# A change to a kernel

A Trainium2 kernel in Tile. Each change is traced through the code before it is run; then its result is given, and at the end why.

## The inputs

From the reference program:

~~~python
D_MODEL = 1024
BATCH = 1
SEQ = 512
DEPTH = 1
GRID_W = 64
CTX_LEN = 256
EPS = 1e-6
N_MOD = 6
SSD_EXPAND = 2
D_SSD = SSD_EXPAND * D_MODEL
SSD_HEADDIM = 64
SSD_HEADS = D_SSD // SSD_HEADDIM
SSD_GROUPS = 4
SSD_HPG = SSD_HEADS // SSD_GROUPS
SSD_STATE = 128
SSD_CONV = 3
SSD_CHUNK = 128
D_BC = SSD_GROUPS * SSD_STATE
D_XBC = D_SSD + 2 * D_BC
DT_MIN = 1e-3
DT_MAX = 1e-1
ATT_HEADS = 16
ATT_KV_HEADS = 4
ATT_GROUP = ATT_HEADS // ATT_KV_HEADS
ATT_HEADDIM = 64
WINDOW = 128
ATT_BLOCK = 128
D_Q = ATT_HEADS * ATT_HEADDIM
D_KV = ATT_KV_HEADS * ATT_HEADDIM
ROPE_BASE = 10000.0
D_FF = 2816
FFN_CONV = 3
N_BRANCH = 2
Z0 = 0
XBC0 = Z0 + D_SSD
DT0 = XBC0 + D_XBC
Q0 = DT0 + 2 * SSD_HEADS
K0 = Q0 + D_Q
V0 = K0 + D_KV
G0 = V0 + D_KV
D_IN = G0 + N_BRANCH * D_MODEL
CHUNK = 64
MEM_LEN = 256
NEG = -1e30
FOX_HEAD_DIM = 64
D_FOX = 3 * D_MODEL // 4
FOX_HEADS = D_FOX // FOX_HEAD_DIM
Q_BLOCK = 128
D_S5 = 3 * D_MODEL // 4
S5_GROUP = 16
S5_GROUPS = D_S5 // S5_GROUP
def setup_inputs(seed=0):
    out = dict(first_inputs(seed))
    for name, value in second_inputs(seed + 1).items():
        if name != "x":
            out[name + "_2"] = value
    return out
def setup_inputs(seed=0):
    import zlib
    import numpy as np
    out = dict(_drawn_inputs(seed))
    spreads = {}
    factors = {'ctx': 3.76,
     'b_mod': 5.101,
     'norm1_g': 4.253,
     'norm2_g': 3.496,
     'ssd_conv_b': 8.0,
     'ssd_d': 51.156,
     'ssd_norm_g': 6.457,
     'att_sink': 8.0,
     'ffn_conv_b': 8.0,
     'g_norm_2': 8.0,
     'g_mem_norm_2': 8.0,
     'g_final_2': 8.349,
     'b_merge_2': 41.701,
     'lam_re_2': 64.0,
     'lam_im_2': 64.0,
     'log_step_2': 62.712,
     's5_b_re_2': 64.0,
     's5_b_im_2': 64.0,
     's5_c_re_2': 64.0,
     's5_c_im_2': 64.0,
     'b_glu_2': 64.0}
    for name, (base, spread) in spreads.items():
        noise = np.random.default_rng([zlib.crc32(name.encode()), seed]).standard_normal(out[name].shape)
        drawn = base * np.exp(spread * noise) if base else spread * noise
        out[name] = __import__('jax').numpy.asarray(drawn.astype(out[name].dtype))
    for name, factor in factors.items():
        out[name] = (out[name] * factor).astype(out[name].dtype)
    return out
~~~

## The kernel

This version passes the check below. Parts that the changes do not touch are left out, as marked.

~~~python
from contextlib import ExitStack
import numpy as np
import concourse.bass as bass
import concourse.tile as tile
from concourse import mybir
F32 = mybir.dt.float32
F32R = mybir.dt.float32r
BF16 = mybir.dt.bfloat16
AF = mybir.ActivationFunctionType
ALU = mybir.AluOpType
AX = mybir.AxisListType
PSUM = bass.MemoryType.PSUM
DRAM = bass.MemoryType.DRAM
P = 128
L = 512
LC = 256
LT = LC + L
KD = 8
EPS = 1e-6
TWO_PI = float(2.0 * np.pi)
MAGIC = 12582912.0
COL_NAMES = [
# ... lines 23 to 29 left out
COL_OFF = {}
# ... lines 31 to 34 left out
NCOL = _o
T_XBC, T_DT, T_Q, T_K, T_Z, T_G = 0, 24, 25, 33, 35, 51
N_TA = 67
U_Q, U_K, U_FL, U_GF, U_U, U_GS, U_QM, U_GM, U_GL = 0, 6, 12, 13, 19, 25, 31, 35, 39
N_TB = 63
S5_ORDER = np.arange(768).reshape(6, 8, 16).transpose(0, 2, 1).reshape(-1)
def _fm(v):
    return np.ascontiguousarray(np.asarray(v).reshape(-1, P).T)
def _wtiles(w):
    k, m = w.shape
    return w.reshape(k // P, P, m // P, P).transpose(2, 1, 0, 3)
def _wrows(w, width):
    k, m = w.shape
    return w.reshape(k // P, P, m // width, width).transpose(2, 1, 0, 3)
def lay_out(d):
# ... lines 50 to 61 left out
    cols["dtb"] = np.tile(d["ssd_dt_bias"][0].reshape(64), 2)[:, None]
    cols["alog"] = np.tile(d["ssd_a_log"][0].reshape(64), 2)[:, None]
    cols["dskip"] = _fm(np.repeat(d["ssd_d"][0], 64))
    cols["ssdg"] = _fm(d["ssd_norm_g"][0])
    cols["sink"] = np.tile(d["att_sink"][0][None], (P, 1))
# ... lines 67 to 109 left out
    def dup(t):
        return np.concatenate([t, t], axis=0)
    lr = dup(d["lam_re_2"][0].T)
    li = dup(d["lam_im_2"][0].T)
    ls = np.tile(d["log_step_2"][0][None], (P, 1))
# ... lines 115 to 129 left out
    sgn = np.tile(np.concatenate([-np.ones(16), np.ones(16)]), 2)[:, None]
    cos = np.tile(np.cos(ang), (2, 1))
    sin = np.tile(np.sin(ang) * sgn, (2, 1))
# ... lines 133 to 135 left out
def emit(ctx, tc, A, out, dbg=None):
    nc = tc.nc
    dbg = dbg or {}
    def pool(name, bufs=1, **kw):
        return tc.tile_pool(name=name, bufs=bufs, reuse_waits="tile", **kw) if "space" not in kw else \
            tc.tile_pool(name=name, bufs=bufs, **kw)
    cst = ctx.enter_context(pool("cst"))
    wp = ctx.enter_context(pool("wp"))
    banks = {}
    def set_banks(n):
        if banks:
            banks["s"].close()
        banks["s"], banks["n"] = ExitStack(), n
        banks["p"] = banks["s"].enter_context(tc.tile_pool(name=f"pd{n}", bufs=1, space=PSUM, side="right",
                                                           reuse_waits="tile"))
    set_banks(3)
    ctx.callback(lambda: banks["s"].close())
    V, S, G, T, DMA, QS = nc.vector, nc.scalar, nc.gpsimd, nc.tensor, nc.sync, nc.gpsimd
    def act(o, i, f, **kw):
        S.activation(o, i, f, **kw)
    def tt(o, a, b, op, eng=V):
        eng.tensor_tensor(o, a, b, op=op)
    def stt(o, a, s, b, op0, op1):
        V.scalar_tensor_tensor(o, a, s, b, op0=op0, op1=op1)
    def f(ap):
        return ap.bitcast(F32)
    MUL, ADD, SUB, MAX, MIN = ALU.mult, ALU.add, ALU.subtract, ALU.max, ALU.min
    cols = cst.tile([P, NCOL], F32, name="cols")
    DMA.dma_start(out=cols, in_=A["cols"])
    def col(n, i=0, w=1):
        o = COL_OFF[n][0] + i
        return cols[:, o:o + w]
    cs_t = cst.tile([P, 576], F32, name="cs_t")
# ... lines 169 to 171 left out
    cbf = cst.tile([P, 384], BF16, name="cbf")
# ... lines 173 to 175 left out
    sel = cst.tile([P, 64], F32R, name="sel")
    V.tensor_copy(sel, cs_t[:, 512:576])
    def bank(name="d"):
        return banks["p"].tile([P, 512], F32, tag="d", name=name, bufs=banks["n"])
    def load_w(src, n=1024):
        raw = wp.tile([P, 1024], F32, tag="raw", name="raw", bufs=3)
        hi = wp.tile([P, 1024], F32R, tag="whi", name="whi", bufs=2)
        lo = wp.tile([P, 1024], F32R, tag="wlo", name="wlo", bufs=2)
        DMA.dma_start(out=raw[:, :n], in_=src)
        act(hi[:, :n], raw[:, :n], AF.Copy)
        tt(lo[:, :n], raw[:, :n], f(hi[:, :n]), SUB)
        return hi, lo
    def mm3(ps, wh, wl, ah, al, first, last):
        T.matmul(ps, lhsT=wh, rhs=ah, start=first, stop=False)
        T.matmul(ps, lhsT=wh, rhs=al, start=False, stop=False)
        T.matmul(ps, lhsT=wl, rhs=ah, start=False, stop=last)
    def dense(src, kts, acts, outs, k0=0, kall=None):
        kall = kall or kts
        done = 0
        while done < kts:
            n = min(8, kts - done)
            hi, lo = load_w(src[:, done * P:(done + n) * P], n * P)
            for j in range(n):
                k = k0 + done + j
                for (ah, al), ps in zip(acts, outs):
                    mm3(ps, hi[:, j * P:(j + 1) * P], lo[:, j * P:(j + 1) * P],
                        ah(k), al(k), k == 0, k == kall - 1)
            done += n
    def flat(ap):
        return ap.rearrange("p k m -> p (k m)")
    def split(hi, lo, v):
        act(hi, v, AF.Copy)
        tt(lo, v, f(hi), SUB)
    def tok_ms(pl, pst, acc, n, dim, nm):
        nt = n // P
        ps = pst("cs")
        for t in range(nt):
            T.matmul(ps[:, t:t + 1], lhsT=acc[:, t * P:(t + 1) * P], rhs=ones[:, 0:1], start=True, stop=True)
        v = pl.tile([P, nt], F32, tag=f"rv{nm}", name=f"rv{nm}")
        V.tensor_scalar(v, ps[:, 0:nt], 1.0 / dim, EPS, op0=MUL, op1=ADD)
        return v
    def rsqrt(v):
        act(v, v, AF.Sqrt)
        V.reciprocal(v, v)
    def to_rows(pl, pst, r, n, nm, tag=None, bufs=1):
        pb = pst("bc")
        for t in range(n // P):
            T.matmul(pb[:, t * P:(t + 1) * P], lhsT=r[:, t:t + 1].to_broadcast([P, P]), rhs=ident,
                     start=True, stop=True)
        o = pl.tile([P, n], F32, tag=tag or f"rb{nm}", name=f"rb{nm}", bufs=bufs)
        act(o, pb[:, 0:n], AF.Copy)
        return o
    def colsum_rstd(pl, pst, acc, n, dim, nm, **kw):
        v = tok_ms(pl, pst, acc, n, dim, nm)
        rsqrt(v)
        return to_rows(pl, pst, v, n, nm, **kw)
    def sumsq(pl, src, n, nm, tag=None, bufs=2):
        acc = pl.tile([P, n], F32, tag=tag or f"sa{nm}", name=f"sa{nm}", bufs=bufs if tag else 1)
        act(acc, src(0), AF.Square)
        for k in range(1, KD):
            sq = pl.tile([P, n], F32, tag=tag or f"sq{nm}", name=f"sq{nm}", bufs=bufs)
            act(sq, src(k), AF.Square)
            tt(acc, acc, sq, ADD)
        return acc
    def modulated(pl, x, hi, lo, gain, shift, n, tag, bufs):
        v = pl.tile([P, n], F32, tag=tag, name="mv", bufs=bufs)
        V.tensor_scalar(v, x, gain, shift, op0=MUL, op1=ADD)
        split(hi, lo, v)
    def dump(name, ap, idx=None):
        if name in dbg:
            dst = dbg[name]
            DMA.dma_start(out=dst if idx is None else dst[idx], in_=ap)
    modx = cst.tile([P, 6, 8], F32, name="modx")
    b1 = ExitStack()
    pb1 = b1.enter_context(pool("pb1"))
    hl = pb1.tile([P, 2, KD, L], F32R, name="hl")
    hc = pb1.tile([P, 2, KD, LC], F32R, tag="hcy", name="hc")
    p1 = pb1.tile([P, KD, L], F32, name="p1")
    modc = pb1.tile([P, 2, 8], F32, name="modc")
    csil = cst.tile([P, 8, 32], F32, name="csil")
    V.memset(csil, 0.0)
    cc = pb1.tile([P, 8, 2], F32, name="cc")
    DMA.dma_start(out=cc, in_=A["cc"])
    act(csil[:, :, 0:2], cc, AF.Silu)
    def mod_steps(r, src, step=2):
# ... lines 261 to 268 left out
        sb = cst.tile([P, 256], F32, tag="modsb", name="modsb")
# ... lines 270 to 279 left out
    def mod_raw(r):
        def src(k):
            raw = wp.tile([P, 1024], F32, tag="raw", name="raw", bufs=3)
            DMA.dma_start(out=raw, in_=A["w_mod"][k * P:(k + 1) * P, r * 1024:(r + 1) * 1024])
            return raw
        return src
    def run(steps):
        for _ in steps:
            pass
    g1 = cst.tile([P, 8], F32, name="g1")
    g1c = cst.tile([P, 8], F32, name="g1c")
    g2 = cst.tile([P, 8], F32, name="g2")
    with pool("pin") as pin, tc.tile_pool(name="pn", bufs=1, space=PSUM, reuse_waits="tile") as pn:
        def pnb(name="n"):
            return pn.tile([P, 512], F32, tag="n", name=name, bufs=2)
        ct = pin.tile([P, KD, LC], F32, name="ct")
        xt = pin.tile([P, KD, L], F32, name="xt")
# ... lines 297 to 299 left out
        def mod_pair(r):
            w = {}
            def src(k):
                if k % 2 == 0:
                    w[0] = pin.tile([P, 2, 1024], F32, tag="wm", name="wm", bufs=4)
                    DMA.dma_start(out=w[0], in_=A["w_mod"][k * P:(k + 2) * P, r * 1024:(r + 1) * 1024]
                                  .rearrange("(k p) m -> p k m", p=P))
                return w[0][:, k % 2]
            return src
# ... lines 309 to 319 left out
        for k in range(KD):
            v = pin.tile([P, LC], F32, tag="mvc", name="mvc", bufs=2)
# ... lines 322 to 327 left out
    dump("hl", hl.rearrange("p a k t -> p (a k t)").bitcast(F32))
    def proj(t, both):
        a = bank("pl")
        if both:
            c = bank("pc")
            dense(flat(A["w_ta"][t]), KD, [actl, actc], [a, c[:, 0:LC]])
            return a, c[:, 0:LC]
        dense(flat(A["w_ta"][t]), KD, [actl], [a])
        return a
    def conv(pl, ps, n, w0, w1, w2, b, o, tag):
        t = pl.tile([P, n], F32, tag=tag, name=tag, bufs=2 if n == L else 1)
        act(t, ps, AF.Identity, scale=w1, bias=b)
        stt(t[:, 1:n], ps[:, 0:n - 1], w0, t[:, 1:n], MUL, ADD)
        stt(t[:, 0:n - 1], ps[:, 1:n], w2, t[:, 0:n - 1], MUL, ADD)
        act(o, t, AF.Silu)
    def v3(ap, c):
        return ap.rearrange("p (c l) -> p c l", c=c)
    pss = ExitStack()
    ro = pss.enter_context(pool("rowsout"))
    ps = pss.enter_context(tc.tile_pool(name="pss", bufs=1, space=PSUM, reuse_waits="tile"))
    def psb():
        return ps.tile([P, 512], F32, tag="b", name="b", bufs=2)
    def pst(name="t"):
        return ps.tile([P, 512], F32, tag="t", name=name, bufs=2)
    ar = ro.tile([P, L], F32R, name="ar")
    er = ro.tile([P, L], F32R, name="er")
    dwt = ro.tile([P, 6, P], F32, name="dwt")
    tdec = ro.tile([P, 64, 4], F32, name="tdec")
    ssq = pb1.tile([P, L], F32, name="ssq")
    with pool("rows") as rp:
        pl_, pc_ = proj(T_DT, True)
        v = rp.tile([P, LT], F32, name="v")
        act(v[:, 0:LC], pc_, AF.Identity, bias=col("dtb"))
        act(v[:, LC:LT], pl_, AF.Identity, bias=col("dtb"))
        e = rp.tile([P, LT], F32, name="e")
# ... lines 363 to 365 left out
        dtv = rp.tile([P, LT], F32, name="dtv")
        stt(dtv, v, 0.0, e, MAX, ADD)
        ea = rp.tile([P, 1], F32, name="ea")
# ... lines 369 to 371 left out
        mres = rp.tile([P, LT], F32, name="mres")
# ... lines 373 to 377 left out
        cum = rp.tile([P, LT], F32, name="cum")
# ... lines 379 to 382 left out
        dw = rp.tile([P, LT], F32, name="dw")
        V.tensor_copy(dw[0:64], dtv[0:64])
        for q0, fwd in ((64, True), (96, False)):
            r_ = slice(q0, q0 + 32)
            end = LC - 1 if fwd else 0
            tt(dw[r_, 0:LC], cum[r_, end:end + 1].to_broadcast([32, LC]), cum[r_, 0:LC], SUB)
            c3 = v3(cum[r_, LC:LT], 4)
            end = P - 1 if fwd else 0
            tt(v3(dw[r_, LC:LT], 4), c3[:, :, end:end + 1].to_broadcast([32, 4, P]), c3, SUB)
        act(dw[64:128], dw[64:128], AF.Exp)
# ... lines 393 to 398 left out
        al = rp.tile([P, L], F32, name="al")
        act(al, la[:, LC:LT], AF.Exp)
        tt(al, al, mres[:, LC:LT], MUL, eng=G)
        ec = rp.tile([P, L], F32, name="ec")
        act(ec, cum[:, LC:LT], AF.Exp)
        tmp = rp.tile([P, L], F32R, name="tmp")
# ... lines 405 to 408 left out
        tot = rp.tile([64, 4], F32, name="tot")
# ... lines 410 to 412 left out
        rr = rp.tile([64, 64, 4], F32, name="rr")
        tt(rr, ident[0:64, 0:64].unsqueeze(2).to_broadcast([64, 64, 4]),
           tot.unsqueeze(1).to_broadcast([64, 64, 4]), MUL)
        pt = pst("tdec")
        T.matmul(pt[:, 0:256], lhsT=ones[0:64, :], rhs=rr.rearrange("p a c -> p (a c)"), start=True, stop=True)
        act(tdec, pt[:, 0:256].rearrange("p (a c) -> p a c", a=64), AF.Copy)
    sp = pss.enter_context(pool("ssd"))
    dump("dwt", dwt.rearrange("p a b -> p (a b)"))
    def cw(t):
        return col("cw0", t), col("cw1", t), col("cw2", t), col("cb", t)
    def to_tm(srcs, dst):
        for d0, blocks in srcs:
            pt = pst("xT")
            n = len(blocks)
            for c, b in enumerate(blocks):
                T.transpose(pt[:, c * P:(c + 1) * P], b, ident)
            act(dst[:, d0:d0 + n], v3(pt[:, 0:n * P], n), AF.Copy)
    def both(t, tag, bufs, tm, tmbufs):
        a, c = proj(t, True)
        xc = sp.tile([P, LC], F32, tag="xc", name="xc")
        conv(sp, c, LC, *cw(t), xc, "cvc")
        x = sp.tile([P, L], F32, tag=tag, name=tag, bufs=bufs)
        conv(sp, a, L, *cw(t), x, "cv")
        xt_ = sp.tile([P, 6, P], F32, tag=tm, name=tm, bufs=tmbufs)
        to_tm([(0, [xc[:, j * P:(j + 1) * P] for j in range(2)]),
               (2, [x[:, j * P:(j + 1) * P] for j in range(4)])], xt_)
        return x, xt_
    grp = {}
    def ssd_group(g):
        bl, btm = both(16 + g, "bl", 2, "btm", 2)
        t = 20 + g
        a = proj(t, False)
        cl = sp.tile([P, L], F32, tag="cl", name="cl", bufs=2)
        conv(sp, a, L, *cw(t), cl, "cv")
        cbt = sp.tile([P, L], F32, tag="cbt", name="cbt", bufs=2)
        pt = pst("cb")
        for c in range(4):
            T.matmul(pt[:, c * P:(c + 1) * P], lhsT=bl[:, c * P:(c + 1) * P], rhs=cl[:, c * P:(c + 1) * P],
                     start=True, stop=True)
        act(cbt, pt, AF.Copy)
        grp[g] = (btm, cl, cbt)
    ORDER = ((2, 3, 4), (5, 4, 3))
    pend = {}
    def ssd_in(kt):
        g = kt // 4
        if kt % 4 == 0:
            ssd_group(g)
        btm = grp[g][0]
        xs, xtm = both(kt, "xs", 3, "xtm", 2)
        hin = []
        for d in range(2):
            xw = sp.tile([P, 6, P], F32, tag="xw", name="xw", bufs=2)
            w0 = 64 + d * 32 + 2 * kt
            for c0, c1 in ((0, 5),) if d == 0 else ((0, 2), (3, 6)):
                tt(xw[:, c0:c1].rearrange("p c (h e) -> p c h e", h=2),
                   xtm[:, c0:c1].rearrange("p c (h e) -> p c h e", h=2),
                   dwt[:, c0:c1, w0:w0 + 2].unsqueeze(3).to_broadcast([P, c1 - c0, 2, 64]), MUL,
                   eng=V)
            pst_ = pst("st")
            for n in range(4):
                cs = (0, 1) if n == 0 else (ORDER[d][n - 1],)
                for x, c in enumerate(cs):
                    T.matmul(pst_[:, n * P:(n + 1) * P], lhsT=btm[:, c], rhs=xw[:, c],
                             start=(x == 0), stop=(x == len(cs) - 1))
            hst = sp.tile([P, 4, P], F32, tag="hst", name="hst", bufs=4)
            dec = tdec[:, d * 32 + 2 * kt:d * 32 + 2 * kt + 2]
            act(hst[:, 0], pst_[:, 0:P], AF.Copy)
            for n in range(1, 4):
                for j in range(2):
                    e_ = slice(64 * j, 64 * j + 64)
                    stt(hst[:, n, e_], hst[:, n - 1, e_], dec[:, j, n:n + 1], pst_[:, n * P + 64 * j:n * P + 64 * j + 64],
                        MUL, ADD)
            hin.append(hst)
        a = proj(T_Z + kt, False)
        zs = sp.tile([P, L], F32, tag="zs", name="zs", bufs=2)
        act(zs, a, AF.Silu)
        pend[kt] = (xs, xtm, hin, zs)
    yh, yl = {}, {}
    def ssd_heads(kt):
        xs, xtm, hin, zs = pend.pop(kt)
        btm, cl, cbt = grp[kt // 4]
        mh, cf = {}, {}
        for j in range(2):
            h = 2 * kt + j
            es = []
            for d in range(2):
                r = 32 * d + h
                pa = psb()
                T.matmul(pa, lhsT=sel[:, r:r + 1].to_broadcast([P, P]), rhs=ar, start=True, stop=True)
                inj = sp.tile([P, 4, P], F32, tag="inj", name="inj", bufs=2)
                for c in range(4):
                    act(inj[:, c], ident, AF.Copy, scale=dwt[:, 2 + c, r:r + 1])
                e_ = sp.tile([P, L], F32, tag="es", name="es", bufs=3)
                i2 = inj.rearrange("p c l -> p (c l)")
                if d == 0:
                    V.tensor_tensor_scan(e_, pa, i2, 0.0, op0=MUL, op1=ADD)
                else:
                    V.tensor_tensor_scan(e_[:, ::-1], pa[:, ::-1], i2[:, ::-1], 0.0, op0=MUL, op1=ADD)
                es.append(e_)
                pe = psb()
                T.matmul(pe, lhsT=sel[:, r:r + 1].to_broadcast([P, P]), rhs=er, start=True, stop=True)
                cf[j, d] = sp.tile([P, L], F32, tag="cf", name="cf", bufs=4)
                tt(cf[j, d], pe, cl, MUL)
            m = sp.tile([P, L], F32, tag="mh", name="mh", bufs=2)
            tt(m, es[0], es[1], ADD)
            tt(m, m, cbt, MUL)
            mh[j] = m
        py = ps.tile([P, 512], F32, tag="y", name="y", bufs=1)
        for c in range(4):
            sl = slice(c * P, (c + 1) * P)
            for step in range(3):
                for j in range(2):
                    fs_ = slice(64 * j, 64 * j + 64)
                    if step == 0:
                        lt, rh = xtm[:, 2 + c, fs_], mh[j][:, sl]
                    else:
                        n = c if step == 1 else 3 - c
                        lt, rh = hin[step - 1][:, n, fs_], cf[j, step - 1][:, sl]
                    T.matmul(py[64 * j:64 * j + 64, sl], lhsT=lt, rhs=rh, start=(step == 0), stop=(step == 2))
        stt(xs, xs, col("dskip", kt), py, MUL, ADD)
        dump("y", xs, kt)
        tt(xs, xs, zs, MUL)
        if kt == 0:
            act(ssq, xs, AF.Square)
        else:
            sq = sp.tile([P, L], F32, tag="cv", name="sq", bufs=2)
            act(sq, xs, AF.Square)
            tt(ssq, ssq, sq, ADD, eng=G)
        yh[kt] = sp.tile([P, L], F32R, tag="yh", name="yh", bufs=5)
        yl[kt] = sp.tile([P, L], F32R, tag="yl", name="yl", bufs=5)
        act(yh[kt], xs, AF.Copy, scale=col("ssdg", kt))
        stt(yl[kt], xs, col("ssdg", kt), f(yh[kt]), MUL, SUB)
    def ssd_out(g):
        for mp in range(4):
            hi, lo = load_w(A["w_os"][g, mp].rearrange("p a k m -> p (a k m)"))
            for m2 in range(2):
                m = 2 * mp + m2
                po = bank("po")
                for k in range(4):
                    o = (m2 * 4 + k) * P
                    mm3(po, hi[:, o:o + P], lo[:, o:o + P], yh[4 * g + k], yl[4 * g + k], k == 0, k == 3)
                if g == 0:
                    act(p1[:, m], po, AF.Copy)
                else:
                    tt(p1[:, m], p1[:, m], po, ADD)
    ssd_in(0)
    for kt in range(16):
        if kt < 15:
            ssd_in(kt + 1)
        if kt % 4 == 0 and kt:
            ssd_out(kt // 4 - 1)
        ssd_heads(kt)
    for r in (2, 3):
        run(mod_steps(r, mod_raw(r)))
    ssd_out(3)
    pss.close()
    pat = ExitStack()
    ap_ = pat.enter_context(pool("att"))
    p2 = ap_.tile([P, KD, L], F32, name="p2")
    yab = ap_.tile([P, 2, 4, L], F32R, name="yab")
    psa = ExitStack()
    qp = psa.enter_context(pool("attw"))
    set_banks(2)
    psa.callback(lambda: set_banks(3))
    ps = psa.enter_context(tc.tile_pool(name="psa", bufs=1, space=PSUM, reuse_waits="tile"))
    kx = qp.tile([P, 4, 2, LT], F32R, name="kx")
    vx = qp.tile([P, 6, 256], F32, name="vx")
    rope = qp.tile([P, 2, L], F32, name="rope")
    DMA.dma_start(out=rope, in_=A["rope"].rearrange("p (a t) -> p a t", a=2))
    SWAP = [(j + 16) % 32 for j in range(32)]
    def pst(name="t"):
        return ps.tile([P, 512], F32, tag="t", name=name, bufs=2)
    def roped(u, o):
        sw = qp.tile([P, L], F32, tag="sw", name="sw")
        V.stream_shuffle(sw, u, SWAP)
        tt(o, u, rope[:, 0], MUL, eng=G)
        tt(sw, sw, rope[:, 1], MUL)
        tt(o, o, sw, ADD)
    ry = colsum_rstd(qp, pst, ssq, L, 2048.0, "y")
    for i in range(2):
        a, c = proj(T_K + i, True)
        kk = qp.tile([P, LT], F32, tag="kk", name="kk", bufs=1)
        act(kk[:, 0:LC], c, AF.Copy)
        u = qp.tile([P, L], F32, tag="u", name="u")
# ... lines 597 to 605 left out
    def proj_tm(toks, wv, o):
        for t, (ah, al_) in enumerate(toks):
            pv = bank("pv")
            for k in range(KD):
                w_h, w_l = wv[k // 4]
                wsl = slice((k % 4) * 256, (k % 4) * 256 + 256)
                T.matmul(pv[:, 0:256], lhsT=ah(k), rhs=w_h[:, wsl], start=(k == 0), stop=False)
                T.matmul(pv[:, 0:256], lhsT=al_(k), rhs=w_h[:, wsl], start=False, stop=False)
                T.matmul(pv[:, 0:256], lhsT=ah(k), rhs=w_l[:, wsl], start=False, stop=(k == KD - 1))
            act(o[t], pv[:, 0:256], AF.Copy)
    def tok(h, t):
        return (lambda k: h[:, 0, k, t * P:(t + 1) * P], lambda k: h[:, 1, k, t * P:(t + 1) * P])
    wv = [load_w(A["w_v"][:, 4 * i:4 * i + 4].rearrange("p k m -> p (k m)")) for i in range(2)]
    proj_tm([tok(hc, t) for t in range(2)] + [tok(hl, t) for t in range(4)], wv, [vx[:, t] for t in range(6)])
    yaa = pb1.tile([P, 2, 4, L], F32R, tag="hcy", name="yaa")
    def softmax_rows(srcs, sink, pl, width, bufs):
        n = len(srcs)
        nm = pl.tile([P, 4], F32, tag="nm", name="nm", bufs=4)
        sm = pl.tile([P, 4], F32, tag="sm", name="sm", bufs=4)
        res = []
        for j, mk in enumerate(srcs):
            src = mk()
            V.tensor_reduce(nm[:, j:j + 1], src, axis=AX.X, op=MAX)
            if sink is None:
                V.tensor_scalar(nm[:, j:j + 1], nm[:, j:j + 1], -1.0, None, op0=MUL)
            else:
                V.tensor_scalar(nm[:, j:j + 1], nm[:, j:j + 1], sink, -1.0, op0=MAX, op1=MUL)
            w = src.shape[1]
            p = pl.tile([P, width], F32, tag="p", name="p", bufs=bufs)
            act(p[:, 0:w], src, AF.Exp, bias=nm[:, j:j + 1], accum_out=sm[:, j:j + 1])
            res.append(p[:, 0:w])
        if sink is not None:
            es = pl.tile([P, 4], F32, tag="es", name="es", bufs=2)
            act(es[:, 0:n], nm[:, 0:n], AF.Exp, bias=sink)
            tt(sm[:, 0:n], sm[:, 0:n], es[:, 0:n], ADD)
        V.reciprocal(sm[:, 0:n], sm[:, 0:n])
        for j in range(n):
            V.tensor_scalar(res[j], res[j], sm[:, j:j + 1], None, op0=MUL)
        return res
    def transposed(blocks, pl, nb, bufs):
        o = pl.tile([P, nb, P], F32, tag="pt", name="pt", bufs=bufs)
        for b0 in range(0, len(blocks), 4):
            bs = blocks[b0:b0 + 4]
            pt = pst("pT")
            for j, b in enumerate(bs):
                T.transpose(pt[:, j * P:(j + 1) * P], b, ident)
            act(o[:, b0:b0 + len(bs)], v3(pt[:, 0:len(bs) * P], len(bs)), AF.Copy)
        return o
    def split_heads(pl, r):
        qq = pl.tile([P, 2, L], F32R, tag="qq", name="qq", bufs=2)
        act(qq[0:64, 0], r[0:64], AF.Copy)
        act(qq[64:128, 1], r[64:128], AF.Copy)
        tt(qq[64:128, 0], r[0:64], f(qq[0:64, 0]), SUB)
        tt(qq[0:64, 1], r[64:128], f(qq[64:128, 1]), SUB)
        return qq
    def window(n):
        if n == 0:
            return [(0, 0, 512)], {0: 256, 1: 384}, (0, 512)
        if n == 3:
            return [(0, 0, 256), (256, 512, 256)], {2: 256, 3: 384}, (0, 512)
        return ([(256, 0, 256), (512, 256 + (n - 1) * P, 384)],
                {n - 1 + j: 512 + j * P for j in range(3)}, (256, 896))
    qs = {}
    def att_q(i):
        a = proj(T_Q + i, False)
        u = qp.tile([P, L], F32, tag="u", name="u")
        act(u, a, AF.Copy, scale=0.125)
        r = qp.tile([P, L], F32, tag="r", name="r")
        roped(u, r)
        qs[i] = split_heads(qp, r)
    def att(i):
        kv = i // 2
        qq = qs.pop(i)
        py = ps.tile([P, 512], F32, tag="y", name="y", bufs=1)
        def score(n, hh):
            if n in (0, 3):
                sc = ps.tile([P, 512], F32, tag="s1", name="s1", bufs=1)
            else:
                sc = ps.tile([P, 1024], F32, tag="s2", name="s2", bufs=1)
# ... lines 685 to 695 left out
        for ns in ((0, 1), (3, 2)):
            pts = {}
            for hh in range(2):
                pr = softmax_rows([lambda n=n: score(n, hh) for n in ns], col("sink", 2 * i + hh), qp, 640, 4)
                for x, n in enumerate(ns):
                    nb = 5 if n in (1, 2) else 4
                    pts[n, hh] = transposed([pr[x][:, c * P:(c + 1) * P] for c in range(nb)], qp, 5, 4)
            for n in ns:
                kbs = [0, 1] + [2 + j for j in (n - 1, n, n + 1) if 0 <= j < 4]
                for x, kb in enumerate(kbs):
                    for hh in range(2):
                        T.matmul(py[64 * hh:64 * hh + 64, n * P:(n + 1) * P],
                                 lhsT=vx[:, kb, kv * 64:kv * 64 + 64], rhs=pts[n, hh][:, x],
                                 start=(x == 0), stop=(x == len(kbs) - 1))
        ya = yaa if i < 4 else yab
        act(ya[:, 0, i % 4], py, AF.Copy)
        tt(ya[:, 1, i % 4], py, f(ya[:, 0, i % 4]), SUB)
    def half_proj(w, ya, consume):
        for mp in range(4):
            hi, lo = load_w(w[mp].rearrange("p a k m -> p (a k m)"))
            for m2 in range(2):
                po = bank("po")
                for k in range(4):
                    o = (m2 * 4 + k) * P
                    mm3(po, hi[:, o:o + P], lo[:, o:o + P], ya[:, 0, k], ya[:, 1, k], k == 0, k == 3)
                consume(2 * mp + m2, po)
            yield
    def gate_ssd(m):
        a = proj(T_G + m, False)
        t = qp.tile([P, L], F32, tag="u", name="tg")
        act(t, a, AF.Tanh, scale=0.5)
        tt(p1[:, m], p1[:, m], ry, MUL, eng=G)
        stt(p1[:, m], t, 1.0, p1[:, m], ADD, MUL)
# ... lines 729 to 743 left out
    pxs = ExitStack()
    px = pxs.enter_context(pool("px", side="right"))
    pkv = pxs.enter_context(pool("pkv", side="right"))
    x1 = px.tile([P, KD, L], F32, tag="px", name="x1")
    mk = [pkv.tile([P, 2, 256], F32R, tag=f"mk{h}", name=f"mk{h}") for h in range(4)]
    mvx = pkv.tile([P, 2, 512], F32, name="mvx")
    DMA.dma_start(out=x1, in_=A["xT"])
    mgs = ExitStack()
    mp_ = mgs.enter_context(pool("mrg"))
    mgh = mp_.tile([P, KD, L], F32R, name="mgh")
    mgl = mp_.tile([P, KD, L], F32R, name="mgl")
    def att_half(m, po):
        a = proj(T_G + 8 + m, False)
        t = mp_.tile([P, L], F32, tag="tg", name="tg", bufs=3)
        act(t, a, AF.Tanh, scale=0.5)
        tt(p2[:, m], p2[:, m], po, ADD)
        stt(p2[:, m], t, 1.0, p2[:, m], ADD, MUL)
        tt(p1[:, m], p1[:, m], p2[:, m], ADD)
        act(mgh[:, m], p1[:, m], AF.Copy, scale=0.5)
        stt(mgl[:, m], p1[:, m], 0.5, f(mgh[:, m]), MUL, SUB)
    run(half_proj(A["w_oa"][1], yab, att_half))
    actm = (lambda k: mgh[:, k], lambda k: mgl[:, k])
    acc = mp_.tile([P, L], F32, name="accf")
    for m in range(KD):
# ... lines 768 to 772 left out
        else:
            sq = mp_.tile([P, L], F32, tag="tg", name="sqf", bufs=3)
# ... lines 775 to 777 left out
    rf_ = pkv.tile([P, 4], F32, name="rf")
# ... lines 779 to 788 left out
    def s5_operators(so, pso):
        n_s = [0]
        def sm(shape=(48,), dt=F32, tag=None):
            n_s[0] += 1
            nm = f"sm{n_s[0]}"
            return so.tile([P] + list(shape), dt, tag=tag or nm, name=nm)
# ... lines 795 to 801 left out
        def ts(o, a, s1, op0):
            V.tensor_scalar(o, a, s1, None, op0=op0)
        def frac(x, k):
            ts(k, x, MAGIC, ADD)
            ts(k, k, MAGIC, SUB)
            tt(x, x, k, SUB)
        inv = 1.0 / (2.0 * np.pi)
        def cut(v):
            m, e_ = np.frexp(v)
            return float(np.ldexp(np.round(m * 4096.0) / 4096.0, e_))
        c1 = cut(inv)
        c2_ = cut(inv - c1)
# ... lines 814 to 839 left out
        def b3(ap, n):
            return ap.unsqueeze(2).to_broadcast([P, 48, n])
# ... lines 842 to 905 left out
        def op_maps(q):
            gs_ = slice(8 * q, 8 * q + 8)
            bc_ = so.tile([P, 4, P], F32, tag="bc_", name="bc_")
            DMA.dma_start(out=bc_, in_=A["s5p"][:, 144:].rearrange("p (a n) -> p a n", a=4)[:, :, P * q:P * q + P])
            def w4(n, k):
                return bc_[:, n].rearrange("p (g c) -> p g c", g=8).unsqueeze(2).to_broadcast([P, 8, k, 16])
            bm = so.tile([P, 8, 8, 16], F32, tag="bm", name="bm")
            cm = so.tile([P, 8, 9, 16], F32, tag="cm", name="cm")
            x_ = so.tile([P, 8, 9, 16], F32, tag="x_", name="x_")
# ... lines 915 to 917 left out
            x_ = so.tile([P, 8, 9, 16], F32, tag="x_", name="x_")
# ... lines 919 to 923 left out
        def op_mm(q):
            bm, cm = maps.pop(q)
            w1 = so.tile([P, 8, 9, 16], F32, tag="x_", name="w1o").rearrange("p g k c -> p (g k c)")[:, 0:1024] \
                .rearrange("p (g n) -> p g n", g=8)
            for hf_ in range(2):
                pt = pso.tile([P, 512], F32, tag="o5", name="o5")
# ... lines 930 to 934 left out
            pk = pso.tile([P, 512], F32, tag="o5", name="k5")
# ... lines 936 to 941 left out
            ks = so.tile([P, 2, 256], F32, tag="ks", name="ks")
# ... lines 943 to 947 left out
        def op_rot(q):
            gs_ = slice(8 * q, 8 * q + 8)
            e3 = so.tile([P, 3, 8, 64], F32, tag="e3", name="e3o")
            G.memset(e3[:, 0, :, 0:1], 1.0)
            G.memset(e3[:, 1, :, 0:1], 0.0)
            x_ = so.tile([P, 2, 8, 32], F32, tag="xe", name="xe")
# ... lines 954 to 974 left out
    so = ExitStack()
    spool = so.enter_context(pool("s5o", side="right"))
    fs = ExitStack()
    fd = fs.enter_context(pool("ffnd"))
    fu_s = ExitStack()
    fu = fu_s.enter_context(pool("ffnu"))
    hf = fu.tile([P, 2, KD, L], F32R, name="hf")
    def ft(nm):
        return fu.tile([P, L], F32, tag="ft", name=nm, bufs=6)
    rb = to_rows(fu, bank, rf_, L, "f", tag="ft", bufs=6)
    for k in range(KD):
        t = ft("mt")
        tt(t, x1[:, k], rb, MUL, eng=G if k % 2 else V)
        act(t, t, AF.Identity, scale=g2[:, k:k + 1], bias=modx[:, 3, k:k + 1])
        split(hf[:, 0, k], hf[:, 1, k], t)
    run(mod_steps(5, mod_raw(5)))
    actf = (lambda k: hf[:, 0, k], lambda k: hf[:, 1, k])
    def conv_raw(pa, t, o):
        act(o, pa, AF.Identity, scale=col("fw1", t), bias=col("fb", t))
        stt(o[:, 1:L], pa[:, 0:L - 1], col("fw0", t), o[:, 1:L], MUL, ADD)
        stt(o[:, 0:L - 1], pa[:, 1:L], col("fw2", t), o[:, 0:L - 1], MUL, ADD)
    ps5_s = ExitStack()
    s5_steps = s5_operators(spool, ps5_s.enter_context(tc.tile_pool(name="ps5o", bufs=1, space=PSUM, reuse_waits="tile")))
    S5_UP = (2, 3, 4, 5, 6, 8, 13, 15, 17, 18, 19, 20, 21)
    def ffn_up(half):
        ph, pl2 = [], []
        for j in range(11):
# ... lines 1002 to 1012 left out
            uh = fd.tile([P, L], F32R, tag="uh", name="uh", bufs=14)
            ul = fd.tile([P, L], F32R, tag="ul", name="ul", bufs=14)
# ... lines 1015 to 1020 left out
    def ffn_down(half, actu, after):
        for m in range(KD):
            po = bank("pdn")
            dense(A["w_down"][m, :, 11 * half:11 * half + 11].rearrange("p k m -> p (k m)"), 11, [actu], [po])
            stt(x1[:, m], po, modx[:, 5, m:m + 1], x1[:, m], MUL, ADD)
            after(m)
            if half == 0 and m in (1, 4, 7):
                next(s5_steps, None)
    fgn = cst.tile([P, 8], F32, name="fgn")
# ... lines 1030 to 1033 left out
    nrm_s = ExitStack()
    nrm = nrm_s.enter_context(pool("nrm"))
    a1 = nrm.tile([P, L], F32, name="a1")
    a2 = nrm.tile([P, L], F32, name="a2")
    def squares(m):
        for a_, kw in ((a1, {}), (a2, {"scale": col("fg", m)})):
            if m == 0:
                act(a_, x1[:, m], AF.Square, **kw)
            else:
                sq = nrm.tile([P, L], F32, tag="sq", name="sq", bufs=3)
                act(sq, x1[:, m], AF.Square, **kw)
                tt(a_, a_, sq, ADD)
# ... lines 1046 to 1048 left out
    mem_s = ExitStack()
    mp0 = mem_s.enter_context(pool("mem"))
    pe_s = ExitStack()
    pe = pe_s.enter_context(tc.tile_pool(name="pe", bufs=1, space=PSUM, reuse_waits="tile"))
    def peb(name="n"):
        return pe.tile([P, 512], F32, tag="n", name=name, bufs=3)
    mt = mp0.tile([P, KD, 256], F32, tag="mt", name="mt")
    DMA.dma_start(out=mt, in_=A["memT"])
    hm = mp0.tile([P, 2, KD, 256], F32R, name="hm")
    acc = sumsq(mp0, lambda k: mt[:, k], 256, "m", tag="tm")
    rb = colsum_rstd(mp0, peb, acc, 256, 1024.0, "m")
    for k in range(KD):
        t = mp0.tile([P, 256], F32, tag="tm", name="tm", bufs=2)
# ... lines 1062 to 1067 left out
    i1 = nrm.tile([P, 4], F32, name="i1")
# ... lines 1069 to 1075 left out
    b2 = ExitStack()
    pb2 = b2.enter_context(pool("pb2", side="right"))
    h2 = pb2.tile([P, 2, KD, L], F32R, name="h2")
    yf = pb2.tile([P, 6, L], F32, name="yf")
    acth = (lambda k: h2[:, 0, k], lambda k: h2[:, 1, k])
    rb = to_rows(nrm, peb, v2, L, "h")
    for k in range(KD):
        t = nrm.tile([P, L], F32, tag="sq", name="t2", bufs=3)
# ... lines 1084 to 1088 left out
    for t2 in range(2):
        xo = mp0.tile([P, 2, 1024], F32, tag="mt", name="xo")
# ... lines 1091 to 1121 left out
    hb = cst.tile([P, 32], F32, name="hb")
    V.tensor_scalar(hb[:, 0:24], col("bmerge", 0, 24), 0.5, None, op0=MUL)
    V.tensor_scalar(hb[:, 24:30], col("bglu", 0, 6), 0.5, None, op0=MUL)
    def proj2(t):
        a = bank("p2")
        dense(flat(A["w_tb"][t]), KD, [acth], [a])
        return a
    def gate2(ps_, o):
        act(o, ps_, AF.Tanh, scale=0.5)
        stt(o, o, 1.0, ps_, ADD, MUL)
    uf = px.tile([P, KD, L], F32, tag="px", name="uf")
    sta = ExitStack()
    s5 = sta.enter_context(pool("s5"))
    qp = sta.enter_context(pool("fox"))
    ps = sta.enter_context(tc.tile_pool(name="psf", bufs=1, space=PSUM, reuse_waits="tile"))
    def p5t(name="x5"):
        return ps.tile([P, 512], F32, tag="x5", name=name, bufs=1)
    def xx(nm):
        return s5.tile([P, L], F32, tag="xx", name=nm, bufs=5)
    def swap(o, i_):
        act(o[0:64], i_[64:128], AF.Copy)
        act(o[64:128], i_[0:64], AF.Copy)
# ... lines 1144 to 1147 left out
    def s5_in(q):
        up = v3(xx("up"), 8)
        V.tensor_copy(up, uf[:, q].rearrange("p (j i) -> p i j", i=8))
        ub = s5.tile([P, 8, 64], F32, tag="ub", name="ub", bufs=2)
        for i in range(8):
            QS.dma_start(out=ub[16 * i:16 * i + 16], in_=up[:, i])
        w1 = s5.tile([P, 8, P], F32, tag="w1", name="w1")
        e3 = s5.tile([P, 3, 8, 64], F32, tag="e3", name="e3")
        DMA.dma_start(out=w1, in_=s5w1[q])
        DMA.dma_start(out=e3, in_=s5e[:, :, 8 * q:8 * q + 8])
        s_ub[q], s_w1[q], s_e3[q] = ub, w1, e3
    def s5_state(q):
        ub, w1, e3 = s_ub[q], s_w1.pop(q), s_e3.pop(q)
        c2 = s5.tile([P, 8, 9, 16], F32, tag="c2", name="c2")
        w3 = s5.tile([P, 8, P], F32, tag="w3", name="w3")
# ... lines 1163 to 1168 left out
        for g in range(8):
            T.matmul(px5[:, g * 64:g * 64 + 64], lhsT=w1[:, g], rhs=ub[:, g], start=True, stop=True)
        xr, xw, gr = xx("xr"), xx("xw"), xx("gr")
        swap(xw, px5)
        tt(xr, px5, ec_, MUL)
        tt(xw, xw, es_, MUL)
        tt(xr, xr, xw, ADD)
        V.tensor_tensor_scan(gr, d0, xr, 0.0, op0=MUL, op1=ADD)
        xw = xx("xw2")
        swap(xw, gr)
        tt(gr, gr, ec_, MUL)
        tt(xw, xw, es_, MUL)
        hs = s5.tile([P, 8, 65], F32, tag="hs", name="hs")
        V.memset(hs[:, :, 0:1], 0.0)
        tt(hs[:, :, 1:65], v3(gr, 8), v3(xw, 8), SUB)
        s_hs[q] = (hs, c2, w3)
    def s5_y(q):
# ... lines 1186 to 1194 left out
        yp = s5.tile([P, 8, 64], F32, tag="yp", name="yp")
# ... lines 1196 to 1198 left out
    def s5_gelu(q):
        yv = xx("yv")
        stt(yv.rearrange("p (j i) -> p j i", i=8), uf[:, q].rearrange("p (j i) -> p j i", i=8), col("s5d", q),
            s_yp.pop(q).rearrange("p i j -> p j i"), MUL, ADD)
        dump("s5raw", yv, q)
        t = xx("t5")
        act(t, yv, AF.Square)
        V.tensor_scalar(t, t, 0.044715, 1.0, op0=MUL, op1=ADD)
        tt(t, t, yv, MUL)
        act(t, t, AF.Tanh, scale=float(np.sqrt(2.0 / np.pi)))
        stt(uf[:, q], t, 1.0, yv, ADD, MUL)
    def s5_slots():
        for k in range(9):
            for lag, fn in ((3, s5_gelu), (2, s5_y), (1, s5_state), (0, s5_in)):
                if 0 <= k - lag < 6:
                    fn(k - lag)
            yield
    s5_slot = s5_slots()
    def pst(name="t"):
        return ps.tile([P, 512], F32, tag="t", name=name, bufs=1)
    def ptile(nm):
        return qp.tile([P, 512], F32, tag="p", name=nm, bufs=4)
    def rtile(nm):
        return qp.tile([P, L], F32, tag="r", name=nm, bufs=2)
    lf = qp.tile([P, L], F32R, name="lf")
    rf = qp.tile([P, L], F32R, name="rf")
    sel4 = qp.tile([P, 32], F32, name="sel4")
    vx = qp.tile([P, 4, 768], F32, name="vx2")
    def fox_v(b):
        wv = [load_w(A["w_v2"][b, :, 4 * i:4 * i + 4].rearrange("p k m -> p (k m)")) for i in range(2)]
        proj_tm([tok(h2, t) for t in range(4)], wv, [vx[:, t, b * 256:(b + 1) * 256] for t in range(4)])
    def fox_f():
# ... lines 1231 to 1242 left out
        tmp = qp.tile([P, L], F32R, tag="lh", name="ftmp", bufs=2)
# ... lines 1244 to 1254 left out
    def fox_in(i):
# ... lines 1256 to 1258 left out
        kh = qp.tile([P, 2, L], F32R, tag="kh", name="kh", bufs=2)
        kl = qp.tile([P, L], F32R, tag="kl", name="kl", bufs=2)
# ... lines 1261 to 1269 left out
    def fox(i):
        kh, kl, qq = f_in.pop(i)
        pts = {}
        for hh in range(2):
            h = 2 * i + hh
            lh = qp.tile([P, L], F32R, tag="lh", name="lh", bufs=2)
            V.tensor_scalar(lh, f(lf), sel4[:, h:h + 1], None, op0=MUL)
            def score(n, hh=hh, lh=lh):
                sc = ps.tile([P, 512], F32, tag="s", name="s", bufs=2)
                w = max(256, (n + 1) * P)
                ql = qq[:, hh, n * P:(n + 1) * P]
                h0 = 64 * hh
                T.matmul(sc[:, 0:w], lhsT=ql, rhs=kh[:, hh, 0:w], start=True, stop=False)
                T.matmul(sc[:, 0:w], lhsT=ql[h0:h0 + 64], rhs=kl[h0:h0 + 64, 0:w], start=False, stop=False)
                T.matmul(sc[:, 0:w], lhsT=lh[:, n * P:(n + 1) * P], rhs=rf[:, 0:w], start=False, stop=False)
                T.matmul(sc[:, n * P:(n + 1) * P], lhsT=identb, rhs=le_b, start=False, stop=True)
                return sc[:, 0:(n + 1) * P]
# ... lines 1287 to 1292 left out
        py = ps.tile([P, 512], F32, tag="y", name="y", bufs=1)
# ... lines 1294 to 1305 left out
    def mem_in(h):
        a = proj2(U_QM + h)
        r = rtile("r")
        act(r, a, AF.Copy, scale=float(128.0 ** -0.5))
        qq = qp.tile([P, 2, L], F32R, tag="qq", name="qm", bufs=2)
        split(qq[:, 0], qq[:, 1], r)
        f_in["m", h] = qq
    def mem(h):
        qq = f_in.pop(("m", h))
        def score(n):
            sc = ps.tile([P, 512], F32, tag="s", name="s", bufs=2)
            ql = [qq[:, j, n * P:(n + 1) * P] for j in range(2)]
            mm3(sc[:, 0:256], ql[0], ql[1], mk[h][:, 0], mk[h][:, 1], True, True)
            return sc[:, 0:256]
# ... lines 1320 to 1325 left out
        py = ps.tile([P, 512], F32, tag="y", name="y", bufs=1)
# ... lines 1327 to 1333 left out
        ym.append(pkv.tile([P, L], F32, tag=f"mk{h}", name=f"ym{h}"))
# ... lines 1335 to 1350 left out
    fin = ExitStack()
    mp_ = fin.enter_context(pool("fin"))
    def spt(nm):
        return mp_.tile([P, L], F32R, tag="sp", name=nm, bufs=20)
    def tg(nm):
        return mp_.tile([P, L], F32, tag="tg", name=nm, bufs=3)
    y5 = ([], [])
    with pool("glu") as gl:
        g5h = gl.tile([P, 6, L], F32R, name="g5h")
        g5l = gl.tile([P, 6, L], F32R, name="g5l")
# ... lines 1361 to 1364 left out
        for m in range(6):
            a = proj2(U_GS + m)
            s = gl.tile([P, L], F32, tag="sg5", name="sg5", bufs=2)
# ... lines 1368 to 1378 left out
            if "s5" in dbg:
                V.tensor_scalar(s, t, 0.125, None, op0=MUL)
                dump("s5", s, m)
    fo = fin.enter_context(pool("fo"))
    mgh = fo.tile([P, KD, L], F32R, name="mgh2")
    mgl = fo.tile([P, KD, L], F32R, name="mgl2")
    gf = fo.tile([P, 1024], F32, name="gf")
    o = [fo.tile([P, 1024], F32, name=f"o{t}") for t in range(4)]
    acc = px.tile([P, KD, L], F32, tag="px", name="accm")
    def split_all(src):
        r = ([], [])
        for v in src:
            h_, l_ = spt("sph"), spt("spl")
            split(h_, l_, v)
            r[0].append(h_)
            r[1].append(l_)
        return r
# ... lines 1396 to 1414 left out
    b2.close()
    wo_p = fin.enter_context(pool("wo", side="right"))
    pm = fin.enter_context(tc.tile_pool(name="pfin", bufs=1, space=PSUM, reuse_waits="tile"))
    DMA.dma_start(out=gf, in_=A["gfin"][0].partition_broadcast(P))
    for t in range(4):
        DMA.dma_start(out=o[t], in_=x2d[:, t])
    st = fo.tile([P, 4, 4], F32, name="st")
    def out_mm(po, t, kc, hi, lo):
        for j in range(2):
            k = 2 * kc + j
            ah, al_ = mgh[:, k, t * P:(t + 1) * P], mgl[:, k, t * P:(t + 1) * P]
            wh, wl = hi[:, j * 512:(j + 1) * 512], lo[:, j * 512:(j + 1) * 512]
            T.matmul(po, lhsT=ah, rhs=wh, start=(k == 0), stop=False)
            T.matmul(po, lhsT=al_, rhs=wh, start=False, stop=False)
            T.matmul(po, lhsT=ah, rhs=wl, start=False, stop=(k == KD - 1))
    def out_end(po, t, n):
        sl = slice(n * 512, (n + 1) * 512)
        tt(o[t][:, sl], o[t][:, sl], po, ADD)
        sq = tg("sqo")
        act(sq, o[t][:, sl], AF.Square, accum_out=st[:, t, n:n + 1])
    po = [pm.tile([P, 512], F32, tag="o", name="po", bufs=4) for _ in range(4)]
# ... lines 1436 to 1442 left out
    for kc in range(4):
        raw = wp.tile([P, 1024], F32, tag="raw", name="raw", bufs=3)
        DMA.dma_start(out=raw, in_=A["w_out2"][1, :, 2 * kc:2 * kc + 2].rearrange("p k m -> p (k m)"))
        hi = wo_p.tile([P, 1024], F32R, name=f"woh{kc}")
        lo = wo_p.tile([P, 1024], F32R, name=f"wol{kc}")
        split(hi, lo, raw)
        wo.append((hi, lo))
    for t in range(4):
        p_ = pm.tile([P, 512], F32, tag="o", name="po", bufs=4)
# ... lines 1452 to 1462 left out
INS = ["cols", "xT", "ctxT", "memT", "cc", "w_mod", "w_ta", "w_v", "w_os", "w_oa", "w_out", "w_up", "w_down",
       "w_tb", "w_v2", "w_mk", "w_mv", "w_glu", "w_pf", "w_ps", "w_pm", "w_out2", "gfin", "s5p", "cst", "rope"]
def build(nc, arrays, extra=None):
    A = {n: nc.dram_tensor(f"in_{n}", arrays[n].shape, mybir.dt.from_np(arrays[n].dtype), kind="ExternalInput").ap()
         for n in INS}
    out = nc.dram_tensor("out_0", (L, 1024), F32, kind="ExternalOutput").ap()
    dbg = {n: nc.dram_tensor(f"dbg_{n}", s, F32, kind="ExternalOutput").ap() for n, s in (extra or {}).items()}
    with tile.TileContext(nc, schedule_with_timeline_sim=True) as tc, ExitStack() as ctx:
        emit(ctx, tc, A, out, dbg)
def kernel(**inputs):
    import concourse.bacc as bacc
    from concourse.bass_utils import run_bass_kernel_spmd
    arrays = lay_out(inputs)
    nc = bacc.Bacc("TRN2", target_bir_lowering=False, num_devices=1)
    build(nc, arrays)
    r = run_bass_kernel_spmd(nc, [{f"in_{n}": arrays[n] for n in INS}], core_ids=[0])
    return r.results[0]["out_0"].reshape(1, L, 1024)
~~~

## The check

Each version is built for the chip and then run in the instruction-level simulator with its race detector on. The run must end, and the outputs must be finite and agree with the reference within bounds. A version can fail by a data race, a semaphore race, a deadlock, NaN or inf, wrong values, a read of memory that it has not written, or a refusal by the build. The simulator fills memory that was never written with NaN and refuses most reads of bytes that still belong to an earlier tile. Tile gives a tile its slot at its first write; tiles of one tag take their slots in the order in which the code first writes them, while other ready work may be reordered; a deadlock over slots is found when the kernel is built.

## Change 1, to the kernel above

~~~diff
--- before.py
+++ after.py
@@ -354,7 +354,7 @@
     dwt = ro.tile([P, 6, P], F32, name="dwt")
     tdec = ro.tile([P, 64, 4], F32, name="tdec")
     ssq = pb1.tile([P, L], F32, name="ssq")
-    with pool("rows") as rp:
+    with pool("rows", side="right") as rp:
         pl_, pc_ = proj(T_DT, True)
         v = rp.tile([P, LT], F32, name="v")
         act(v[:, 0:LC], pc_, AF.Identity, bias=col("dtb"))
@@ -417,6 +417,8 @@
         T.matmul(pt[:, 0:256], lhsT=ones[0:64, :], rhs=rr.rearrange("p a c -> p (a c)"), start=True, stop=True)
         act(tdec, pt[:, 0:256].rearrange("p (a c) -> p a c", a=64), AF.Copy)
     sp = pss.enter_context(pool("ssd"))
+    for tag, bufs in ():
+        sp.tile([P, L], F32R if tag != "cf" else F32, tag=tag, name=tag, bufs=bufs)
     dump("dwt", dwt.rearrange("p a b -> p (a b)"))
     def cw(t):
         return col("cw0", t), col("cw1", t), col("cw2", t), col("cb", t)
@@ -484,7 +486,7 @@
                         MUL, ADD)
             hin.append(hst)
         a = proj(T_Z + kt, False)
-        zs = sp.tile([P, L], F32, tag="zs", name="zs", bufs=2)
+        zs = sp.tile([P, L], F32, tag="zs", name="zs", bufs=1)
         act(zs, a, AF.Silu)
         pend[kt] = (xs, xtm, hin, zs)
     yh, yl = {}, {}
@@ -499,10 +501,10 @@
                 r = 32 * d + h
                 pa = psb()
                 T.matmul(pa, lhsT=sel[:, r:r + 1].to_broadcast([P, P]), rhs=ar, start=True, stop=True)
-                inj = sp.tile([P, 4, P], F32, tag="inj", name="inj", bufs=2)
+                inj = sp.tile([P, 4, P], F32, tag="inj", name="inj", bufs=1)
                 for c in range(4):
                     act(inj[:, c], ident, AF.Copy, scale=dwt[:, 2 + c, r:r + 1])
-                e_ = sp.tile([P, L], F32, tag="es", name="es", bufs=3)
+                e_ = sp.tile([P, L], F32, tag="es", name="es", bufs=2)
                 i2 = inj.rearrange("p c l -> p (c l)")
                 if d == 0:
                     V.tensor_tensor_scan(e_, pa, i2, 0.0, op0=MUL, op1=ADD)
@@ -511,9 +513,9 @@
                 es.append(e_)
                 pe = psb()
                 T.matmul(pe, lhsT=sel[:, r:r + 1].to_broadcast([P, P]), rhs=er, start=True, stop=True)
-                cf[j, d] = sp.tile([P, L], F32, tag="cf", name="cf", bufs=4)
+                cf[j, d] = sp.tile([P, L], F32, tag="cf", name="cf", bufs=2)
                 tt(cf[j, d], pe, cl, MUL)
-            m = sp.tile([P, L], F32, tag="mh", name="mh", bufs=2)
+            m = sp.tile([P, L], F32, tag="mh", name="mh", bufs=1)
             tt(m, es[0], es[1], ADD)
             tt(m, m, cbt, MUL)
             mh[j] = m
@@ -538,8 +540,8 @@
             sq = sp.tile([P, L], F32, tag="cv", name="sq", bufs=2)
             act(sq, xs, AF.Square)
             tt(ssq, ssq, sq, ADD, eng=G)
-        yh[kt] = sp.tile([P, L], F32R, tag="yh", name="yh", bufs=5)
-        yl[kt] = sp.tile([P, L], F32R, tag="yl", name="yl", bufs=5)
+        yh[kt] = sp.tile([P, L], F32R, tag="yh", name="yh", bufs=3)
+        yl[kt] = sp.tile([P, L], F32R, tag="yl", name="yl", bufs=3)
         act(yh[kt], xs, AF.Copy, scale=col("ssdg", kt))
         stt(yl[kt], xs, col("ssdg", kt), f(yh[kt]), MUL, SUB)
     def ssd_out(g):
~~~

### Trace

**1. Hunks, in order.**
- `with pool("rows", side="right") as rp`: SBUF pool `rows` moves to the right side. Tiles and shapes are unchanged.
- `for tag, bufs in ():` with an `sp.tile` body: pool `ssd`, new loop.
- `zs`: bufs 2 to 1, `[P, 512]` F32.
- `inj`: 2 to 1; `es`: 3 to 2.
- `cf`: 4 to 2; `mh`: 2 to 1.
- `yh` and `yl`: 5 to 3 each, `[P, 512]` F32R.

No semaphore, PSUM bank, index or engine choice is altered.

**2. The rows pool.** Is the keyword accepted, and does the pool end properly? The helper takes its first branch because `"space" not in kw`, and calls `tc.tile_pool(name=name, bufs=bufs, reuse_waits="tile", **kw)`. The passing code sends `side="right"` through that same helper for `px` and `pkv`, so the call form is legal.

The `with` ends after `act(tdec, ...)`, before `sp` opens, and no other SBUF pool on the right is open there (`px` opens much later). While `rows` is open, the left holds cst, wp, pb1 and ro, so the sum of left and right equals the former stack height. No space is added. What later code reads (`ar`, `er`, `dwt`, `tdec`) is allocated in `ro`, not in `rp`. This closes.

**3. The empty loop.** `()` yields no item, so the body never runs. No tile is made, and the names `tag` and `bufs` are not bound by it. Inside `both` they are parameters anyway.

**4. Space in `ssd`.** A `[P, 512]` 4-byte tile is 2048 bytes per partition. The cuts are zs 2048, inj 2048, es 2048, cf 4096, mh 2048, yh 4096 and yl 4096, 20480 bytes in all. Nothing grows, so a refusal for space does not arise from this pool.

**5. `inj`, one slot.** Within `ssd_heads`, each (j, d) writes `inj` with four activations, then one `tensor_tensor_scan` reads it through `i2`. The next (j, d) writes after that scan. No later instruction reads the old `inj`. One slot costs overlap only.

**6. `es`, two slots.** Trip j=0: `es[0]` takes slot 0 and `es[1]` slot 1, and `tt(m, es[0], es[1], ADD)` reads both. Trip j=1, d=0 needs slot 0, free after that add. The add itself needs `m`, so es is clear for j=0, while for j=1 it depends on mh, step 8. By itself es closes.

**7. `zs`, one slot.** The calls run `ssd_in(0)`, `ssd_in(1)`, `ssd_heads(0)`, `ssd_in(2)`, and so on. `act(zs, a, AF.Silu)` for kt=1 is written in the code before `tt(xs, xs, zs, MUL)` of kt=0. Does zs(1) wait for ever on zs(0)? Its slot frees after that multiply, which needs `py`, hence the heads of kt=0. None of those read zs(1), and the bank `a` held by the unfinished Silu is one of three of tag `d`, which the heads do not use. Since other ready work may be reordered, the heads can go ahead of the Silu. This place alone does not prove a cycle. It would be one only under strict program order.

**8. `mh`, one slot, and `cf`, two.** For kt=0, j=0 writes mh[0] in the only slot and cf[0,0], cf[0,1] in the two cf slots. For j=1, cf[1,0] needs the slot of cf[0,0], and `tt(m, es[0], es[1], ADD)` needs the slot of mh[0].

The readers of mh[0] are the step 0, j=0 matmuls for c=0..3, and those of cf[0,0] are step 1, j=0 for c=0..3. In code order, c=0 runs step 0 j=0, then step 0 j=1, which reads mh[1]. Only later does c=1 read mh[0] again. If the TensorE instructions on the one bank `py` keep their written order, this is a cycle: mh[1] waits for mh[0], whose reader at c=1 stands behind the reader of mh[1] at c=0.

Could the j=0 matmuls all be taken first? They write `py[0:64, sl]` and depend on no j=1 data, so the data alone does not forbid it. Whether the builder pins same-bank order across these halves decides this place. The cycle is very likely here but rests on that ordering.

**9. `yh` and `yl`, three slots.** The tag `yh` has one allocation site, `yh[kt] = sp.tile(...)`.
- kt=0: yh[0] takes slot 0.
- kt=1: yh[1] takes slot 1.
- kt=2: yh[2] takes slot 2.
- kt=3: `act(yh[3], xs, AF.Copy, ...)` needs slot 0, so every reader of yh[0] must be done.

The last of those readers are in `ssd_out(0)`, called at kt=4: `mm3(po, ..., yh[4 * g + k], yl[4 * g + k], k == 0, k == 3)`, with m = 0..7 and k = 0..3. So yh[0] is read once per m, for eight different `po`.

Can reordering free it? Suppose the k=0 groups of all m are hoisted. Each writes its own `po = bank("po")`, tag `d`, and `set_banks(3)` gives three banks. So m=0, 1 and 2 can hold banks at most, even with none lent to `ssd_in`. The k=0 matmul for m=3 needs a bank freed by `act(p1[:, m], po, AF.Copy)` of m=0, which reads the finished sum, including k=3. That k=3 group reads yh[3].

The chain is: yh[3] first write, after the last yh[0] read (m=3..7, k=0), after a freed bank, after the m=0 evacuation, after the m=0, k=3 matmuls, after yh[3]. This is a closed cycle, with no timing or reorder freedom left. The same holds for yl[3] and yl[0], through the second matmul of `mm3`.

**10. Middle and last trips.** Group 1 (kt=4..7) would repeat this at yh[7] against yh[4], and group 3 at yh[15] against yh[12], with `ssd_out(3)` after the loop. With five slots the four members of a group fit and one next-group tile fits besides, which agrees with the passing constant. With three, even one group does not fit.

**11. Other kinds of failure.** Could a slot be overwritten early instead, giving wrong values? A tile gets its slot at its first write, and that write waits on the release of the old tile, so the reuse blocks rather than corrupts. No new operand or dtype appears, and no read loses its writer. The partly omitted functions do not touch the tags yh or yl in the printed lines, and `ssd_heads` and `ssd_out` are printed whole.

**12. Weighing.** Certain on every schedule: the cycle of step 9, since four yh tiles must live together in three slots and the three PSUM banks bar early release. Earlier in the code and probable: mh and cf within the first `ssd_heads`. Both are cycles over slots, which are found when the kernel is built. The forecast is a deadlock at the build.

Verdict before the run: it deadlocks (chance of passing: 2 in 100).

### Result

The version deadlocked.

~~~text
DeadlockException: Deadlock detected!
Tile zs_903 (needed by I-904, InstActivation from kernel.py::155) is waiting for a slot of tag 'zs' (without tag= or offset=, a tile's tag is its name) of pool 'ssd' (bufs=1); all of that tag's slots are held by zs_758.
Tile cf_945 (needed by I-946, InstTensorTensor from kernel.py::157) is waiting for a slot of tag 'cf' (without tag= or offset=, a tile's tag is its name) of pool 'ssd' (bufs=2); all of that tag's slots are held by cf_916, cf_929.
Tile mh_960 (needed by I-961, InstTensorTensor from kernel.py::157) is waiting for a slot of tag 'mh' (without tag= or offset=, a tile's tag is its name) of pool 'ssd' (bufs=1); all of that tag's slots are held by mh_931.
Tile b_1140 (needed by I-1141, InstMatmult from kernel.py::503) is waiting for a slot of tag 'b' (without tag= or offset=, a tile's tag is its name) of pool 'pss' (bufs=2); all of that tag's slots are held by b_943, b_956.
Tile inj_1155 (needed by I-1156, InstActivation from kernel.py::155) is waiting for a slot of tag 'inj' (without tag= or offset=, a tile's tag is its name) of pool 'ssd' (bufs=1); all of that tag's slots are held by inj_1142.
Tile xtm_1063 (needed by I-1067, InstActivation from kernel.py::155) is waiting for a slot of tag 'xtm' (without tag= or offset=, a tile's tag is its name) of pool 'ssd' (bufs=2); all of that tag's slots are held by xtm_683, xtm_828.
Tile pc_1233 (needed by I-1243, InstMatmult from kernel.py::189) is waiting for a slot of tag 'd' of pool 'pd3' (bufs=3); all of that tag's slots are held by pl_1107, pl_1232, pl_872.
Tile whi_1472 (needed by I-1475, InstActivation from kernel.py::155) is waiting for a slot of tag 'whi' (without tag= or offset=, a tile's tag is its name) of pool 'wp' (bufs=2); all of that tag's slots are held by whi_1235, whi_1346.
[cut]
~~~

## Trying a fix

Step 8 found the printed cycle: mh_960 waits on mh_931, and cf_945 on cf_916 and cf_929. Step 9's three-slot yh and yl are mended too, though the cut message shows neither. Live sets: two mh, four cf, four yh and four yl.

~~~diff
--- before.py
+++ after.py
@@ -514,7 +514,7 @@
                 pe = psb()
                 T.matmul(pe, lhsT=sel[:, r:r + 1].to_broadcast([P, P]), rhs=er, start=True, stop=True)
-                cf[j, d] = sp.tile([P, L], F32, tag="cf", name="cf", bufs=2)
+                cf[j, d] = sp.tile([P, L], F32, tag="cf", name="cf", bufs=4)
                 tt(cf[j, d], pe, cl, MUL)
-            m = sp.tile([P, L], F32, tag="mh", name="mh", bufs=1)
+            m = sp.tile([P, L], F32, tag="mh", name="mh", bufs=2)
             tt(m, es[0], es[1], ADD)
             tt(m, m, cbt, MUL)
@@ -541,6 +541,6 @@
             act(sq, xs, AF.Square)
             tt(ssq, ssq, sq, ADD, eng=G)
-        yh[kt] = sp.tile([P, L], F32R, tag="yh", name="yh", bufs=3)
-        yl[kt] = sp.tile([P, L], F32R, tag="yl", name="yl", bufs=3)
+        yh[kt] = sp.tile([P, L], F32R, tag="yh", name="yh", bufs=4)
+        yl[kt] = sp.tile([P, L], F32R, tag="yl", name="yl", bufs=4)
         act(yh[kt], xs, AF.Copy, scale=col("ssdg", kt))
         stt(yl[kt], xs, col("ssdg", kt), f(yh[kt]), MUL, SUB)
~~~

Both head halves now coexist, and four yh/yl pairs last until `ssd_out`, which precedes the next group's first write. The patch adds 10240 bytes per partition, leaving `ssd` 10240 below the original. The remaining risk is single-slot `zs`: its next Silu must be passed by the current heads. The held tile inj_1142 indicates that ScalarE work written after I-904 was scheduled, so a pass is likely. Chance of passing: 84 in 100.

The patched version passed the check.

The run confirms that `mh` at 2, `cf` at 4 and `yh` and `yl` at 4 pass together while `zs` and `inj` stay at 1 and `es` at 2; the patched version was not run on a chip. The patch cures the fault for the check. It gives up the cuts of `mh` and `cf` and half of those of `yh` and `yl`. No run tested either hunk of the patch alone.

## Why change 1 failed

The rule is that a tile keeps its slot until its last access, read or write, so tiles of one tag need slots together when a read of the earlier one is ordered after a read of the later one. The code supplies that order: in the `py` loop `for c in range(4)` is outermost, so each half's tiles are read again at c=1 after the other half's at c=0. That the j=0 matmuls were not moved forward follows from the message. Before the change, `bufs=2` for `mh` and `bufs=4` for `cf` held all that one `ssd_heads` reads, and `bufs=5` held a group's `yh` and `yl`.

On a chip. The build stops while the instructions are being ordered, so no program exists and nothing reaches a chip.

The trace in hindsight. The forecast of a deadlock was right. Step 9 was ranked as certain, but the printed message names the fault of step 8, which the trace ranked second as "probable". Step 8's open doubt, whether "the j=0 matmuls all be taken first", is settled by the message: the first `mh` tile was still held.

Step 9 is false in "yh[0] is read once per m": `mm3` passes it as `ah` in two matmuls, so it is read twice per m, 16 times over m = 0..7. The cycle it argues is unaffected, yet no run shows it alone. The patched version does not have it, with four slots.

Step 7 holds: the patched version passes with `zs` at one slot. So do steps 5 and 6, for `inj` at one and `es` at two.

To carry over. When a change lowers `bufs` of a tag, find the last read of each of its tiles. If that read must come after a read of a later tile of the tag, both must hold slots at once. A matmul loop whose outer trips come back to each tile, kept in its written order, is one such case.
